# A change to a kernel

A Trainium2 kernel in Tile. Each change is traced through the code before it is run; then its result is given, and at the end why.

## The inputs

From the reference program:

~~~python
D_MODEL = 2048
BATCH = 1
SEQ = 512
DEPTH = 1
DEC_BATCH = 8
DEC_SEQ = 8
PAST_LEN = 4096
PAGE_SIZE = 128
CONV_WIDTH = D_MODEL // 4
CONV_K = 3
ATT_WIDTH = D_MODEL // 4
ATT_HEADS_PER_GROUP = 4
ATT_HEAD_DIM = ATT_WIDTH // ATT_HEADS_PER_GROUP
DIL_GROUPS = ((128, 1), (512, 4), (2048, 16))
N_DIL = len(DIL_GROUPS)
N_ATT_HEADS = N_DIL * ATT_HEADS_PER_GROUP
POOL_WIDTH = D_MODEL - CONV_WIDTH - ATT_WIDTH
POOL_WINDOWS = (2, 4, 8, 16)
POOL_GROUP = POOL_WIDTH // len(POOL_WINDOWS)
POOL_BUF = max(POOL_WINDOWS) - 1
A_COLS = 3 * CONV_WIDTH
B_COLS = N_DIL * 3 * ATT_WIDTH
IN_COLS = A_COLS + B_COLS + POOL_WIDTH
D_FF = ((8 * D_MODEL // 3 + 127) // 128) * 128
FFN_CONV_K = 3
RMS_EPS = 1e-6
kernel_name = "hymba_conv_dilattn_pool_decoder_step"
_drawn_inputs = setup_inputs
def setup_inputs(seed: int = 0) -> dict:
    key = jax.random.key(seed)
    ks = jax.random.split(key, 24)
    f32 = jnp.float32
    def nrm(k, shape, s):
        return jax.random.normal(k, shape, f32) * s
    hh, dh = ATT_HEADS_PER_GROUP, ATT_HEAD_DIM
    return {
        "x_prompt": nrm(ks[0], (BATCH, SEQ, D_MODEL), 1.0),
        "x_sample": nrm(ks[1], (DEC_BATCH, DEC_SEQ, D_MODEL), 1.0),
        "cache_kv_w128": nrm(ks[2], (DEPTH, DEC_BATCH, min(DIL_GROUPS[0][0], PAST_LEN), 2, hh, dh), 1.0),
        "cache_kv_w512": nrm(ks[3], (DEPTH, DEC_BATCH, min(DIL_GROUPS[1][0], PAST_LEN), 2, hh, dh), 1.0),
        "cache_kv_w2048": nrm(ks[4], (DEPTH, DEC_BATCH, min(DIL_GROUPS[2][0], PAST_LEN), 2, hh, dh), 1.0),
        "state_conv_a": nrm(ks[5], (DEPTH, DEC_BATCH, CONV_K - 1, CONV_WIDTH), 1.0),
        "state_pool": nrm(ks[6], (DEPTH, DEC_BATCH, POOL_BUF, POOL_WIDTH), 1.0),
        "state_ffn_conv": nrm(ks[7], (DEPTH, DEC_BATCH, FFN_CONV_K - 1, D_FF), 1.0),
        "norm1": 1.0 + nrm(ks[8], (DEPTH, D_MODEL), 0.05),
        "w_in": nrm(ks[9], (DEPTH, D_MODEL, IN_COLS), D_MODEL ** -0.5),
        "conv_a_w": nrm(ks[10], (DEPTH, CONV_K, CONV_WIDTH), CONV_K ** -0.5),
        "w_out": nrm(ks[11], (DEPTH, D_MODEL, D_MODEL), D_MODEL ** -0.5),
        "pool_w": nrm(ks[12], (DEPTH, len(POOL_WINDOWS), POOL_GROUP, POOL_GROUP), POOL_GROUP ** -0.5),
        "pool_scale": 1.0 + nrm(ks[13], (DEPTH, POOL_WIDTH), 0.1),
        "norm2": 1.0 + nrm(ks[14], (DEPTH, D_MODEL), 0.05),
        "w_gate": nrm(ks[15], (DEPTH, D_MODEL, D_FF), D_MODEL ** -0.5),
        "w_up": nrm(ks[16], (DEPTH, D_MODEL, D_FF), D_MODEL ** -0.5),
        "ffn_conv_w": nrm(ks[17], (DEPTH, FFN_CONV_K, D_FF), FFN_CONV_K ** -0.5),
        "w_down": nrm(ks[18], (DEPTH, D_FF, D_MODEL), D_FF ** -0.5),
        "final_norm": 1.0 + nrm(ks[19], (D_MODEL,), 0.05),
    }
def setup_inputs(seed=0):
    import zlib
    import numpy as np
    out = dict(_drawn_inputs(seed))
    spreads = {}
    factors = {}
    for name, (base, spread) in spreads.items():
        noise = np.random.default_rng([zlib.crc32(name.encode()), seed]).standard_normal(out[name].shape)
        drawn = base * np.exp(spread * noise) if base else spread * noise
        out[name] = __import__('jax').numpy.asarray(drawn.astype(out[name].dtype))
    for name, factor in factors.items():
        out[name] = (out[name] * factor).astype(out[name].dtype)
    return out
~~~

## The kernel

This version passes the check below. Parts that the changes do not touch are left out, as marked.

~~~python
import math
from contextlib import ExitStack
import numpy as np
import concourse.bass as bass
import concourse.tile as tile
from concourse import mybir
from concourse.masks import make_identity
from concourse._compat import with_exitstack
F32 = mybir.dt.float32
F32R = mybir.dt.float32r
AF = mybir.ActivationFunctionType
ALU = mybir.AluOpType
AX = mybir.AxisListType
P = 128
D = 2048
KD = D // P
NP = 512
NB = 8
NT = 8
HALF = 288
TOK = 2 * HALF
DFF = 5504
NF = DFF // P
EPS = 1e-6
ATT0 = 1536
POOL0 = 6144
DILS = ((128, 1), (512, 4), (2048, 16))
POOLW = (2, 4, 8, 16)
EA = 2 + NP + NB * 10
EC = 15 + NP + NB * 23
# ... lines 31 to 36 stand in the diff
    c = np.zeros((P, C_END), np.float32)
    p = np.arange(P)
    r, ii = p // 32, p % 32
    q = (4 * ii + r)[:, None]
    d = q + 128 - np.arange(256)[None, :]
    c[:, C_G0:C_G0 + 256] = np.where((d >= 0) & (d <= 128), d * gs[0], FAR)
    step = ii[:, None] + 96 - np.arange(224)[None, :]
    c[:, C_G12:C_G12 + 224] = np.where(step >= 0, 4 * step * gs[1], FAR)
    c[:, C_G12 + 224:C_G12 + 448] = np.where((step >= 0) & (step % 4 == 0), 4 * step * gs[2], FAR)
    b, t = np.arange(64) // 8, np.arange(64) % 8
# ... lines 47 to 53 left out
    for g, (_, dil) in enumerate(DILS):
# ... lines 55 to 57 left out
    c[0:64, C_S:C_S + 576] = ds
    c[:, C_F:C_F + 32] = (p % 32)[:, None] == np.arange(32)[None, :]
    c[:, C_R:C_R + 16] = 1.0 / (np.arange(16) + 1.0)
    return c
@with_exitstack
def decoder_step(ctx: ExitStack, tc, I, O):
    nc = tc.nc
    dma = nc.sync.dma_start
    PS = bass.MemoryType.PSUM
    cp = ctx.enter_context(tc.tile_pool(name="const", bufs=1))
    sl = ctx.enter_context(tc.tile_pool(name="slots", bufs=1))
# ... lines 69 to 83 stand in the diff
    def eslot_raw(tag, n):
        return sl.tile([P, n], F32, tag=tag, bufs=SLOT_BUFS[tag], name=nm(tag))
# ... lines 86 to 103 stand in the diff
        nc.vector.tensor_sub(lo[:, :n], dst, hi[:, :n].bitcast(F32))
        return hi, lo
    def wunit(w, k0, nk, c0):
        return wload(w[k0 * P:(k0 + nk) * P, c0:c0 + P].rearrange("(k p) c -> p k c", p=P), nk * P,
                     (("p (k c) -> p k c",), dict(k=nk)))
    def mm3(acc, wh, wl, xt, first, last):
        for h in range(2):
            xh = xt[:, 0, h * HALF:(h + 1) * HALF]
            xl = xt[:, 1, h * HALF:(h + 1) * HALF]
            o = acc[:, h, :HALF]
            nc.tensor.matmul(o, wh, xh, start=first, stop=False)
            nc.tensor.matmul(o, wh, xl, start=False, stop=False)
            nc.tensor.matmul(o, wl, xh, start=False, stop=last)
    def project(w, c0, xs, order):
        acc = acc_tile()
# ... lines 119 to 128 stand in the diff
            nc.scalar.activation(dst[0], src, AF.Copy)
            nc.vector.tensor_sub(dst[1], src, dst[0].bitcast(F32))
        else:
            nc.scalar.activation(dst[0], src, AF.Copy, scale=scale)
            nc.vector.scalar_tensor_tensor(dst[1], src, scale, dst[0].bitcast(F32),
                                           op0=ALU.mult, op1=ALU.subtract)
    def rsqrt(mk, ss, out):
        v, t = mk(), mk()
        nc.vector.tensor_scalar(v, ss, 1.0 / D, EPS, op0=ALU.mult, op1=ALU.add)
# ... lines 138 to 143 left out
    def prm(t):
        return t[:, 0:NP]
    def smp(t):
        return t[:, NP:TOK]
    def smp_bt(t):
        return t[:, NP:TOK].rearrange("p (b t) -> p b t", b=NB)
    def halves(t):
        return t.rearrange("p (h t) -> p h t", h=2)
# ... lines 152 to 155 left out
    with tc.tile_pool(name="ph0", bufs=1) as p0:
# ... lines 157 to 171 left out
        pv = ps_tile()
# ... lines 173 to 177 left out
        for c in range(4):
            if c:
                load_x(c)
            for kk in range(4):
                k = c * 4 + kk
                xt = slot("xs")
                xr = p0.tile([P, TOK], F32, tag="xr", bufs=3, name=nm("xr"))
                for js in ((0, 1, 2), (3, 4)):
                    pt = ps_tile()
# ... lines 187 to 211 left out
        for j in range(5):
            n = P if j < 4 else 64
            pt = ps_tile()
            src = r1p[:, j:j + 1] if j < 4 else r1s
            nc.tensor.transpose(pt[:, :n], src.to_broadcast([n, P]), ident[:n, :n])
            nc.vector.tensor_copy(rstd1[:, j * P:j * P + n], pt[:, :n])
    allk = list(range(KD))
    y_d = [dp.tile([P, TOK], F32, name=f"yd{k}") for k in range(KD)]
    p1 = ctx.enter_context(ExitStack())
    at = p1.enter_context(tc.tile_pool(name="att", bufs=1))
    T576 = 8
    def t576():
        return at.tile([P, TOK], F32, tag="t576", bufs=T576, name=nm("t576"))
    pm = at.tile([P, 1696], F32, name="pm")
    nc.gpsimd.memset(pm, 0.0)
    caches = [I["cache_kv_w128"][0], I["cache_kv_w512"][0], I["cache_kv_w2048"][0]]
    kvp = [O[2][0, 0], O[4][0, 0], O[6][0, 0]]
# ... lines 229 to 274 stand in the diff
                                 k[0][:, off - P + c0:off + P], start=True, stop=True, tile_position=(0, 32 * r))
            for g in (1, 2):
                for r in range(4):
                    nc.tensor.matmul(s[32 * r:32 * r + 32, 128 + g * P:128 + (g + 1) * P],
                                     q[g][:, off + r:off + P:4], class_view(k[g], r),
                                     start=True, stop=True, tile_position=(0, 32 * r))
            sb = at.tile([P, 512], F32, tag="sb", bufs=2, name=nm("sb"))
            nc.vector.scalar_tensor_tensor(sb[:, c0:256], cst[:, C_G0 + c0:C_G0 + 256], ch, s[:, c0:256],
                                           op0=ALU.mult, op1=ALU.add)
            tb = cst[:, C_G12:C_G12 + 448].rearrange("p (g x) -> p g x", g=2)[:, :, 96 - 32 * T:224 - 32 * T]
            nc.vector.scalar_tensor_tensor(sb[:, 256:].rearrange("p (g x) -> p g x", g=2), tb, ch,
                                           s[:, 256:].rearrange("p (g x) -> p g x", g=2),
                                           op0=ALU.mult, op1=ALU.add)
            mx = at.tile([P, 1], F32, tag="mx", bufs=3, name=nm("mx"))
            nc.vector.tensor_reduce(mx, sb[:, c0:], axis=AX.X, op=ALU.max, negate=True)
            l = at.tile([P, 1], F32, tag="l", bufs=3, name=nm("l"))
# ... lines 291 to 297 stand in the diff
            nc.scalar.copy(pT[:, c0:], pt[:, c0:])
            o = ps_tile()
            for a in range(c0 // P, 4):
                for r in range(4):
                    va = vn[0][:, T - 1 + a, :] if a < 2 else vn[a - 1][:, r, :]
                    nc.tensor.matmul(o[32 * r:32 * r + 32, :P], pT[:, a * P + 32 * r:a * P + 32 * r + 32], va,
                                     start=a == c0 // P, stop=a == 3, tile_position=(0, 32 * r))
            ob = at.tile([P, P], F32, tag="ob", bufs=2, name=nm("ob"))
            nc.scalar.activation(ob, o[:, :P], AF.Copy, scale=rl)
            ot = ps_tile()
# ... lines 308 to 334 stand in the diff
                        qb = eslot_raw("eq", 1024)
# ... lines 336 to 342 stand in the diff
                        qv = qb.rearrange("p (a r d) -> p a r d", r=nk, d=P)
                    else:
                        qv = qb.rearrange("p (r d) -> p r d", d=P)
# ... lines 346 to 369 stand in the diff
            nc.tensor.transpose(pc[:64, 192 + g * 64:256 + g * 64], ss[:, 384 + g * 64:448 + g * 64],
                                ident[:64, :64])
        pts = at.tile([P, 192], F32, tag="pts", bufs=1, name=nm("pts"))
# ... lines 373 to 379 stand in the diff
            for tt in range(2):
                nc.gpsimd.tensor_copy(
                    pmx[:, :, 32:164].rearrange("p b (r x) -> p b r x", x=33)[:, :, :, 4 * tt],
# ... lines 383 to 490 stand in the diff
            acc = acc_tile()
            for kk in range(2):
                mm3(acc, hi[:, kk * P:(kk + 1) * P], lo[:, kk * P:(kk + 1) * P], dsl[kk], kk == 0, kk == 1)
# ... lines 494 to 551 stand in the diff
            for g, rows in ((2, 51), (1, 63), (0, 60)):
                win = DILS[g][0]
                n = win - 8
                for a in range(0, n, rows):
                    e_ = min(n, a + rows)
                    yield (kvs[g][b, a:e_].rearrange("r v h d -> (r v h d)"),
                           caches[g][b, a + 8:e_ + 8].rearrange("r v h d -> (r v h d)"))
    pieces = list(roll_pieces())
    TOTAL_STEPS = 16 + 2 * NF + 16 * len(CHUNKS)
    done = [0, 0]
# ... lines 562 to 586 stand in the diff
        nc.vector.tensor_add(halves(x), acc, halves(xr))
        sq = ssq if m == 0 else tmp()
# ... lines 589 to 599 stand in the diff
    rstd2 = tp.tile([P, TOK], F32, name="rstd2")
    ssb = tmp()
# ... lines 602 to 607 stand in the diff
    for j in range(3):
        nc.tensor.transpose(pf[:, j * NF:(j + 1) * NF], fr[:, j, :], ident[:NF, :NF])
    nc.vector.tensor_copy(fcw.rearrange("p j f -> p (j f)"), pf[:, :3 * NF])
    sf = I["state_ffn_conv"][0].rearrange("b r c -> (b r) c")
    f0 = 0
    for ci, nf in enumerate(CHUNKS):
        hn = tp.tile([P, P], F32, tag="hn", bufs=1, name=nm("hn"))
        for f in range(nf):
            dma(hn[f * 16:(f + 1) * 16, :], sf[:, (f0 + f) * P:(f0 + f + 1) * P])
        hp = ps_tile()
        nc.tensor.transpose(hp[:, :nf * 16], hn[:nf * 16, :], ident[:nf * 16, :nf * 16])
        ht = tp.tile([P, 7, 16], F32, tag="ht", bufs=2, name=nm("ht"))
        nc.scalar.copy(ht[:, :nf, :], hp[:, :nf * 16].rearrange("p (f r) -> p f r", r=16))
        nst = tp.tile([P, 7 * 18], F32, tag="nst", bufs=2, name=nm("nst"))
        acts = []
        for f in range(nf):
            ff = f0 + f
            acc = project(w_g, ff * P, h2, allk)
# ... lines 626 to 628 left out
            ev = ext_a(e)
            nc.gpsimd.tensor_copy(ev[:, :, 0:2], ht[:, f, :].rearrange("p (b r) -> p b r", b=NB))
            evac(e[:, 2:2 + NP], ev[:, :, 2:10], acc, rstd2)
            lasts = e[:, NP:NP + 90].rearrange("p (a x) -> p a x", x=10)[:, :, 0:2]
# ... lines 633 to 635 left out
            L = EA - 2
# ... lines 637 to 646 left out
            acc = project(w_u, ff * P, h2, allk)
# ... lines 648 to 653 left out
        sp = ps_tile()
        nc.tensor.transpose(sp[:18 * nf, :P], nst[:, :18 * nf], ident)
        so = tp.tile([P, P], F32, tag="so3", bufs=1, name=nm("so3"))
        nc.scalar.copy(so[:18 * nf, :], sp[:18 * nf, :P])
        cs = slice(f0 * P, (f0 + nf) * P)
        for f in range(nf):
            fs = slice((f0 + f) * P, (f0 + f + 1) * P)
            dma(O[12][0, 0][:, fs], so[2 * f:2 * f + 2, :])
            dma(O[13][0].rearrange("b r c -> (b r) c")[:, fs], so[2 * nf + 16 * f:2 * nf + 16 * f + 16, :])
        for m in range(KD):
            acc = acc_tile()
            hi, lo = wunit(w_d, f0, nf, m * P)
            for f in range(nf):
                mm3(acc, hi[:, f * P:(f + 1) * P], lo[:, f * P:(f + 1) * P], acts[f], f == 0, f == nf - 1)
            nc.vector.tensor_add(halves(x1[m]), acc[:, :, :HALF], halves(x1[m]))
# ... lines 669 to 675 stand in the diff
        dma(gb[c], I["final_norm"][c * 1024:(c + 1) * 1024].partition_broadcast(P))
    yp, ys = O[0][0], O[1].rearrange("b t d -> (b t) d")
    for j in range(5):
        n = P if j < 4 else 64
        outs = [sl.tile([P, 1024], F32, tag="xs", bufs=16, name=nm("fo")) for _ in range(2)]
        sq4 = tp.tile([P, 4], F32, tag="sq4", bufs=2, name=nm("sq4"))
        for c in range(4):
            pt = ps_tile()
            for a in range(4):
                x = x1[c * 4 + a]
                src = x[:, j * P:(j + 1) * P] if j < 4 else smp(x)
# ... lines 687 to 697 left out
        dst = yp[j * P:(j + 1) * P] if j < 4 else ys
# ... lines 699 to 705 left out
         (1, 1, 15, 1024), (1, 8, 15, 1024), (1, 1, 2, 5504), (1, 8, 2, 5504)]
def kernel(**inputs):
    import concourse.bacc as _bacc
    from concourse.bass_utils import run_bass_kernel_spmd as _run
    nc = _bacc.Bacc("TRN2", target_bir_lowering=False, num_devices=1, dynamic_dma_scratch_size=1024)
    arrays, I, O = {}, {}, []
    for name in _INS + ["consts"]:
        a = np.ascontiguousarray(inputs[name]) if name != "consts" else shape_constants()
        arrays[f"in_{name}_dram"] = a
# ... lines 715 to 721 stand in the diff
~~~

## The check

Each version is built for the chip and then run in the instruction-level simulator with its race detector on. The run must end, and the outputs must be finite and agree with the reference within bounds. A version can fail by a data race, a semaphore race, a deadlock, NaN or inf, wrong values, a read of memory that it has not written, or a refusal by the build. The simulator fills memory that was never written with NaN and refuses most reads of bytes that still belong to an earlier tile. Tile gives a tile its slot at its first write; tiles of one tag take their slots in the order in which the code first writes them, while other ready work may be reordered; a deadlock over slots is found when the kernel is built.

## Change 1, to the kernel above

~~~diff
--- before.py
+++ after.py
@@ -31,6 +31,9 @@
 SC = 128 ** -0.5
 FAR = 1e36
 CHUNKS = (6, 6, 6, 6, 6, 6, 5, 2)
+RATE_MAIN = (2.4, 3.0)
+RATE_TAIL = (3.0, 3.5)
+HEAD_MIX = (0, 3, 3)
 C_G0, C_G12, C_S, C_F, C_R, C_END = 0, 256, 704, 1280, 1312, 1328
 def shape_constants():
     gs = [2.0 ** (-8.0 * (4 * g + 1) / 12.0) for g in range(3)]
@@ -69,15 +72,16 @@
     wp = ctx.enter_context(tc.tile_pool(name="weights", bufs=3))
     dp = ctx.enter_context(tc.tile_pool(name="spill", bufs=1, space=bass.MemoryType.DRAM))
     pacc = ctx.enter_context(tc.tile_pool(name="pacc", bufs=2, space=PS))
-    pss = ctx.enter_context(tc.tile_pool(name="pss", bufs=4, space=PS))
+    pss = ctx.enter_context(tc.tile_pool(name="pss", bufs=1, space=PS))
     uid = [0]
     def nm(s):
         uid[0] += 1
         return f"{s}_{uid[0]}"
     def acc_tile():
         return pacc.tile([P, 2, 512], F32, tag="acc", name=nm("acc"))
-    def ps_tile():
-        return pss.tile([P, 512], F32, tag="ps", name=nm("ps"))
+    PS_BUFS = {"ps": 2, "s": 1, "pt": 1}
+    def ps_tile(tag="ps"):
+        return pss.tile([P, 512], F32, tag=tag, bufs=PS_BUFS[tag], name=nm(tag))
     SLOT_BUFS = {"xs": 16, "ek": 2, "ev": 3, "eq": 1}
     def slot(tag):
         return sl.tile([P, 2, TOK], F32R, tag=tag, bufs=SLOT_BUFS[tag], name=nm(tag))
@@ -86,18 +90,21 @@
     ident = cp.tile([P, P], F32, name="ident")
     make_identity(nc, ident)
     cst = cp.tile([P, C_END], F32, name="cst")
-    ones = cp.tile([P, P], F32, name="ones")
-    nc.gpsimd.memset(ones, 1.0)
     vec = cp.tile([P, 68], F32, name="vec")
-    fcw = cp.tile([P, 3, NF], F32, name="fcw")
     rstd1 = cp.tile([P, TOK], F32, name="rstd1")
     G1, G2, CAW, PSC = 0, 16, 32, 44
     def col(i):
         return vec[:, i:i + 1]
+    last_w = [None]
+    def dma_paced(out, in_):
+        i = dma(out, in_)
+        tc.add_manual_dep(i.ins, last_w[0].ins.name,
+                          mybir.DependencyInfo(mybir.DependencyClass.NoSync, mybir.DependencyReason.DATA),
+                          reason="paced by the weights")
     def wload(src, n, view=None):
         raw = wp.tile([P, 1024], F32, tag="wr", name=nm("wr"))
         dst = raw[:, :n]
-        dma(dst if view is None else dst.rearrange(*view[0], **view[1]), src)
+        last_w[0] = dma(dst if view is None else dst.rearrange(*view[0], **view[1]), src)
         hi = wp.tile([P, 1024], F32R, tag="wh", name=nm("wh"))
         lo = wp.tile([P, 1024], F32R, tag="wl", name=nm("wl"))
         nc.scalar.activation(hi[:, :n], dst, AF.Copy)
@@ -119,10 +126,11 @@
         n = len(order)
         for u in range(0, n, 8):
             ks = order[u:u + 8]
-            hi, lo = wunit(w, ks[0], len(ks), c0)
+            k0 = min(ks)
+            hi, lo = wunit(w, k0, len(ks), c0)
             for j, k in enumerate(ks):
-                mm3(acc, hi[:, j * P:(j + 1) * P], lo[:, j * P:(j + 1) * P], xs[k],
-                    u + j == 0, u + j == n - 1)
+                ws = slice((k - k0) * P, (k - k0 + 1) * P)
+                mm3(acc, hi[:, ws], lo[:, ws], xs[k], u + j == 0, u + j == n - 1)
         return acc[:, :, :HALF]
     def split_sb(dst, src, scale=None):
         if scale is None:
@@ -229,46 +237,37 @@
     kvs = [O[3][0], O[5][0], O[7][0]]
     def class_view(t, r):
         return t[:, r:NP:4]
-    def natural_prompt(t, g, kv, h, blocks):
+    def natural(g, h, k, v, vd):
+        for kv, t in ((0, k), (1, v)):
+            blocks = [3] if g == 0 and kv == 0 else [0, 1, 2, 3]
+            pt = ps_tile()
+            for a in blocks:
+                src = t[:, a * P:(a + 1) * P] if g == 0 else class_view(t, a)
+                nc.tensor.transpose(pt[:, a * P:(a + 1) * P], src, ident)
+            b0 = blocks[0]
+            n = at.tile([P, 4, P], F32, tag=("kn", "vn")[kv], bufs=(1, 4)[kv], name=nm("nat"))
+            nc.scalar.copy(n[:, b0:, :], pt[:, b0 * P:].rearrange("p (a d) -> p a d", d=P))
+            if g == 0:
+                dma(kvp[0][:, kv, h, :], n[:, 3, :])
+            else:
+                dma(kvp[g][:, kv, h, :].rearrange("(i r) d -> i r d", r=4), n)
         pt = ps_tile()
-        for a in blocks:
-            if g == 0:
-                src = t[:, a * P:(a + 1) * P]
-            else:
-                src = class_view(t, a)
-            nc.tensor.transpose(pt[:, a * P:(a + 1) * P], src, ident)
-        b0 = blocks[0]
-        n = at.tile([P, 4, P], F32, tag="kn" if kv == 0 else "vn", bufs=2 if kv == 0 else 4, name=nm("nat"))
-        nc.scalar.copy(n[:, b0:, :], pt[:, b0 * P:].rearrange("p (a d) -> p a d", d=P))
-        if g == 0:
-            dma(kvp[0][:, kv, h, :], n[:, 3, :])
-        else:
-            dma(kvp[g][:, kv, h, :].rearrange("(i r) d -> i r d", r=4), n)
+        nc.tensor.transpose(pt[:64, 0:P], smp(k), ident)
+        nc.tensor.transpose(pt[:64, P:2 * P], smp(v), ident)
+        ns = at.tile([64, 2 * P], F32, tag="ns", bufs=2, name=nm("ns"))
+        nc.scalar.copy(ns, pt[:64, :2 * P])
+        win = DILS[g][0]
+        for kv in range(2):
+            dma(kvs[g][:, win - 8:win, kv, h, :], ns[:, kv * P:(kv + 1) * P])
+        dma(vd[:, g, :], ns[:, P:])
         return n
-    def natural_sample(t, tag, bufs):
-        pt = ps_tile()
-        nc.tensor.transpose(pt[:64, :P], smp(t), ident)
-        n = at.tile([64, P], F32, tag=tag, bufs=bufs, name=nm(tag))
-        nc.scalar.copy(n, pt[:64, :P])
-        return n
-    def rows_out(n, g, kv, h):
-        win = DILS[g][0]
-        dma(kvs[g][:, win - 8:win, kv, h, :], n)
     qbn = [0]
-    def att_head(h, q, k, vT):
-        ch = -(2.0 ** (-8.0 * h / 12.0))
-        vn, vs = [], []
-        for g in range(3):
-            vn.append(natural_prompt(vT[g], g, 1, h, [0, 1, 2, 3]))
-            n = natural_sample(vT[g], "vns", 4)
-            rows_out(n, g, 1, h)
-            vs.append(n)
-            natural_prompt(k[g], g, 0, h, [3] if g == 0 else [0, 1, 2, 3])
-            rows_out(natural_sample(k[g], "kns", 2), g, 0, h)
-        yb = at.tile([P, TOK], F32, tag="yb", bufs=2, name=nm("yb"))
+    slope = [-(2.0 ** (-8.0 * h / 12.0)) for h in range(4)]
+    def att_prompt(h, q, k, vn, yb):
+        ch = slope[h]
         for T in range(4):
             off = T * P
-            s = ps_tile()
+            s = ps_tile("s")
             c0 = 128 if T == 0 else 0
             for r in range(4):
                 nc.tensor.matmul(s[32 * r:32 * r + 32, c0:256], q[0][:, off + r:off + P:4],
@@ -291,7 +290,7 @@
             nc.scalar.activation(sb[:, c0:], sb[:, c0:], AF.Exp, bias=mx, scale=1.0, accum_out=l)
             rl = at.tile([P, 1], F32, tag="rl", bufs=3, name=nm("rl"))
             nc.vector.reciprocal(rl, l)
-            pt = ps_tile()
+            pt = ps_tile("pt")
             for a in range(c0 // P, 4):
                 nc.tensor.transpose(pt[:, a * P:(a + 1) * P], sb[:, a * P:(a + 1) * P], ident)
             pT = at.tile([P, 512], F32, tag="pT", bufs=2, name=nm("pT"))
@@ -308,27 +307,38 @@
             nc.tensor.transpose(ot[:, :P], ob, ident)
             nc.vector.tensor_copy(yb[:, off:off + P].rearrange("p (i r) -> p r i", r=4),
                                   ot[:, :P].rearrange("p (r i) -> p r i", r=4))
-        qd = []
+    def sample_new(h, q, k):
+        sn = ps_tile()
         for g in range(3):
-            n = natural_sample(q[g], "qns", 2)
-            d = dp.tile([64, P], F32, name=nm("qd"))
-            dma(d, n)
-            qd.append(d)
-        st = at.tile([P, 3, NB, NT], F32, tag="st", bufs=1, name=nm("st"))
+            nc.tensor.matmul(sn[:64, g * 64:(g + 1) * 64], smp(q[g]), smp(k[g]), start=True, stop=True)
+        snb = at.tile([64, 192], F32, tag="snb", bufs=2, name=nm("snb"))
+        nc.vector.scalar_tensor_tensor(snb, cst[:64, C_S + 384:C_S + 576], slope[h], sn[:64, :192],
+                                       op0=ALU.mult, op1=ALU.add)
+        pt = ps_tile()
         for g in range(3):
+            nc.tensor.transpose(pt[:64, g * P:(g + 1) * P], smp(q[g]), ident)
+        qn = at.tile([64, 3 * P], F32, tag="qn", bufs=1, name=nm("qn"))
+        nc.scalar.copy(qn, pt[:64, :3 * P])
+        qd = dp.tile([64, 3, P], F32, name=nm("qd"))
+        dma(qd.rearrange("r g d -> r (g d)"), qn)
+        return snb, qd
+    def cache_rows(t, g, kv, h, b0, per):
+        ka = caches[g][b0:b0 + per, :, kv, h, :]
+        if g == 0:
+            dma_paced(t[:, :per * P].rearrange("p (b d) -> p b d", b=per), ka.rearrange("b i d -> i b d"))
+        elif g == 1:
+            for b in range(per):
+                dma_paced(t[:, b * 512:(b + 1) * 512].rearrange("p (r d) -> p r d", r=4),
+                          ka[b].rearrange("(i r) d -> i r d", r=4))
+        else:
+            dma_paced(t.rearrange("p (r d) -> p r d", r=8), ka[0].rearrange("(i r) d -> i r d", r=16)[:, 0:8, :])
+    def sample_scores(h, qd, st):
+        for g in (2, 1, 0):
             nk = (1, 4, 8)[g]
             per = 8 // nk
             for b0 in range(0, NB, per):
                 kt = eslot_raw("ek", 1024)
-                ka = caches[g][b0:b0 + per, :, 0, h, :]
-                if g == 0:
-                    dma(kt.rearrange("p (b d) -> p b d", b=8), ka.rearrange("b i d -> i b d"))
-                elif g == 1:
-                    for b in range(per):
-                        dma(kt[:, b * 512:(b + 1) * 512].rearrange("p (r d) -> p r d", r=4),
-                            ka[b].rearrange("(i r) d -> i r d", r=4))
-                else:
-                    dma(kt.rearrange("p (r d) -> p r d", r=8), ka[0].rearrange("(i r) d -> i r d", r=16)[:, 0:8, :])
+                cache_rows(kt, g, 0, h, b0, per)
                 for b in range(per):
                     qbn[0] += 1
                     if qbn[0] % 3 == 0:
@@ -336,7 +346,8 @@
                     else:
                         qb = at.tile([P, 1024], F32, tag="qb", bufs=2, name=nm("qb"))
                     bb = b0 + b
-                    dma(qb, qd[g][bb * 8:(bb + 1) * 8, :].rearrange("t d -> (t d)").partition_broadcast(P))
+                    dma_paced(qb.rearrange("p (t d) -> p t d", d=P),
+                              qd[bb * 8:(bb + 1) * 8, g, :].partition_broadcast(P))
                     kb = kt[:, b * nk * P:(b + 1) * nk * P].rearrange("p (r d) -> p r d", r=nk)
                     if nk < 8:
                         kb = kb.unsqueeze(1).to_broadcast([P, 8 // nk, nk, P])
@@ -346,24 +357,25 @@
                     nc.gpsimd.tensor_mul(qv, qv, kb)
                     nc.vector.tensor_reduce(st[:, g, bb, :], qb.rearrange("p (t d) -> p t d", d=P),
                                             axis=AX.X, op=ALU.add)
+                    yield
+    pmx = pm.rearrange("p (b x) -> p b x", x=424)
+    def sample_values(h, st, snb, vd, yb):
         sa = ps_tile()
         for g in range(3):
             nc.tensor.transpose(sa[:64, g * P:(g + 1) * P], st[:, g].rearrange("p b t -> p (b t)"), ident)
-        sn = ps_tile()
-        for g in range(3):
-            nc.tensor.matmul(sn[:64, g * 64:(g + 1) * 64], smp(q[g]), smp(k[g]),
-                             start=True, stop=True)
         ss = at.tile([64, 576], F32, tag="ss", bufs=1, name=nm("ss"))
-        nc.vector.scalar_tensor_tensor(ss[:, :384], cst[:64, C_S:C_S + 384], ch, sa[:64, :384],
+        nc.vector.scalar_tensor_tensor(ss[:, :384], cst[:64, C_S:C_S + 384], slope[h], sa[:64, :384],
                                        op0=ALU.mult, op1=ALU.add)
-        nc.vector.scalar_tensor_tensor(ss[:, 384:], cst[:64, C_S + 384:C_S + 576], ch, sn[:64, :192],
-                                       op0=ALU.mult, op1=ALU.add)
+        nc.gpsimd.tensor_copy(ss[:, 384:], snb)
         mx = at.tile([64, 1], F32, tag="mxs", bufs=2, name=nm("mx"))
         nc.vector.tensor_reduce(mx, ss, axis=AX.X, op=ALU.max, negate=True)
         l = at.tile([64, 1], F32, tag="ls", bufs=2, name=nm("l"))
         nc.scalar.activation(ss, ss, AF.Exp, bias=mx, scale=1.0, accum_out=l)
         nc.vector.reciprocal(l, l)
         nc.vector.tensor_scalar(ss, ss, l, None, op0=ALU.mult)
+        vs = at.tile([64, 3, P], F32, tag="vs", bufs=1, name=nm("vs"))
+        dma_paced(vs, vd)
+        yield
         pc = ps_tile()
         for g in range(3):
             nc.tensor.transpose(pc[:, g * 64:(g + 1) * 64], ss[:, g * P:(g + 1) * P], ident[:64, :64])
@@ -373,7 +385,6 @@
         ptn = at.tile([64, 192], F32, tag="ptn", bufs=1, name=nm("ptn"))
         nc.scalar.copy(pts, pc[:, :192])
         nc.scalar.copy(ptn, pc[:64, 192:384])
-        pmx = pm.rearrange("p (b x) -> p b x", x=424)
         for rd in range(2):
             pr = [pts[:, g * 64 + rd * 32:g * 64 + rd * 32 + 32] for g in range(3)]
             nc.gpsimd.tensor_copy(pmx[:, :, 0:8], pr[0].rearrange("p (b t) -> p b t", b=4))
@@ -383,108 +394,140 @@
                     pr[1].rearrange("p (b a r) -> p b a r", b=4, a=2)[:, :, tt, :])
             nc.gpsimd.tensor_copy(pmx[:, :, 160:424].rearrange("p b (t x) -> p b t x", x=33)[:, :, :, 0],
                                   pr[2].rearrange("p (b t) -> p b t", b=4))
-            o = ps_tile()
-            cnt = [0]
-            def pv(lhsT, rhs):
-                i = cnt[0]
-                j = i % 4
-                nc.tensor.matmul(o[32 * j:32 * j + 32, :P], lhsT, rhs, start=i < 4, stop=i >= 51,
-                                 tile_position=(0, 32 * j), skip_group_check=True)
-                cnt[0] += 1
-            for g in range(3):
-                pv(ptn[:, g * 64 + rd * 32:g * 64 + rd * 32 + 32], vs[g])
-            for g in range(3):
+            yield
+            ob = at.tile([P, P], F32, tag="os", bufs=1, name=nm("os"))
+            first = True
+            for g in (2, 1, 0):
                 nk = (1, 4, 8)[g]
                 per = (4, 2, 1)[g]
                 base = (0, 1, 5)[g]
                 for c in range(0, 4, per):
-                    b0 = rd * 4 + c
                     vt = eslot_raw("ev", 1024)
-                    va = caches[g][b0:b0 + per, :, 1, h, :]
-                    if g == 0:
-                        dma(vt[:, :512].rearrange("p (b d) -> p b d", b=4), va.rearrange("b i d -> i b d"))
-                    elif g == 1:
-                        for b in range(per):
-                            dma(vt[:, b * 512:(b + 1) * 512].rearrange("p (r d) -> p r d", r=4),
-                                va[b].rearrange("(i r) d -> i r d", r=4))
-                    else:
-                        dma(vt.rearrange("p (r d) -> p r d", r=8),
-                            va[0].rearrange("(i r) d -> i r d", r=16)[:, 0:8, :])
+                    cache_rows(vt, g, 1, h, rd * 4 + c, per)
+                    terms = []
                     for b in range(per):
                         for r in range(nk):
                             po = (c + b) * 416 + (base + r) * 32
-                            pv(pm[:, po:po + 32], vt[:, (b * nk + r) * P:(b * nk + r + 1) * P])
-            ob = at.tile([P, P], F32, tag="ob", bufs=2, name=nm("ob"))
-            nc.scalar.copy(ob, o[:, :P])
+                            terms.append((pm[:, po:po + 32], vt[:, (b * nk + r) * P:(b * nk + r + 1) * P]))
+                    if g == 0:
+                        terms += [(ptn[:, e * 64 + rd * 32:e * 64 + rd * 32 + 32], vs[:, e, :]) for e in range(3)]
+                    o = ps_tile()
+                    for i, (lhsT, rhs) in enumerate(terms):
+                        j = i % 4
+                        nc.tensor.matmul(o[32 * j:32 * j + 32, :P], lhsT, rhs, start=i < 4, stop=i >= len(terms) - 4,
+                                         tile_position=(0, 32 * j), skip_group_check=True)
+                    if first:
+                        nc.vector.tensor_copy(ob, o[:, :P])
+                    else:
+                        nc.vector.tensor_add(ob, o[:, :P], ob)
+                    first = False
+                    yield
             ot = ps_tile()
             nc.tensor.matmul(ot[:, :32], ob, cst[:, C_F:C_F + 32], start=True, stop=True)
             nc.vector.tensor_copy(yb[:, NP + rd * 32:NP + rd * 32 + 32], ot[:, :32])
         dma(y_d[4 + h], yb)
+    scores, values = [], []
+    clock = [0, 0.0, 0.0]
+    hooks = {}
+    def post(delay, fn):
+        hooks.setdefault(clock[0] + delay, []).append(fn)
+    def pump(queue, due):
+        while due >= 1 and queue:
+            try:
+                next(queue[0][0])
+                due -= 1
+            except StopIteration:
+                queue.pop(0)[1]()
+        return min(due, 1.0)
+    def step(rs, rv):
+        for fn in hooks.pop(clock[0], []):
+            fn()
+        clock[1] = pump(scores, clock[1] + rs)
+        clock[2] = pump(values, clock[2] + rv)
+        clock[0] += 1
     def in_proj(c0):
         return project(w_in, c0, xk, allk)
-    for h in range(4):
-        q, k, v = [], [], []
+    def evac(prompt, sample, acc, r):
+        nc.vector.tensor_mul(prompt[:, 0:HALF], acc[:, 0, :], r[:, 0:HALF])
+        nc.vector.tensor_mul(prompt[:, HALF:NP], acc[:, 1, 0:NP - HALF], r[:, HALF:NP])
+        nc.vector.tensor_mul(sample, acc[:, 1, NP - HALF:].rearrange("p (b t) -> p b t", b=NB), smp_bt(r))
+    def head_tiles(h):
+        q, k, vn = [], [], []
+        vd = dp.tile([64, 3, P], F32, name=nm("vd"))
         for g in range(3):
-            for s, dst in enumerate((q, k, v)):
+            for s in range(3):
                 acc = in_proj(ATT0 + g * 1536 + s * 512 + h * P)
                 t = t576()
                 if s == 0:
                     nc.vector.scalar_tensor_tensor(halves(t), acc, SC, halves(rstd1), op0=ALU.mult, op1=ALU.mult)
+                    q.append(t)
                 else:
                     nc.vector.tensor_mul(halves(t), acc, halves(rstd1))
-                dst.append(t)
-        att_head(h, q, k, v)
-    def evac(prompt, sample, acc, r):
-        nc.vector.tensor_mul(prompt[:, 0:HALF], acc[:, 0, :], r[:, 0:HALF])
-        nc.vector.tensor_mul(prompt[:, HALF:NP], acc[:, 1, 0:NP - HALF], r[:, HALF:NP])
-        nc.vector.tensor_mul(sample, acc[:, 1, NP - HALF:].rearrange("p (b t) -> p b t", b=NB), smp_bt(r))
-    sp_state = I["state_pool"][0]
-    pwn = []
-    for u in range(2):
-        pwn.append(None)
+                    if s == 1:
+                        k.append(t)
+                    else:
+                        vn.append(natural(g, h, k[g], t, vd))
+                if (g, s) == (2, 2):
+                    yb = at.tile([P, TOK], F32, tag="yb", bufs=2, name=nm("yb"))
+                    att_prompt(h, q, k, vn, yb)
+                    snb, qd = sample_new(h, q, k)
+                    st = at.tile([P, 3, NB, NT], F32, tag="st", bufs=2, name=nm("st"))
+                    scores.append((sample_scores(h, qd, st),
+                                   lambda: values.append((sample_values(h, st, snb, vd, yb), lambda: None))))
+                yield
     def ext_c(t):
         return t[:, 15 + NP:].rearrange("p (b x) -> p b x", x=23)
-    sp_nat = at.tile([120, 1024], F32, tag="qb", bufs=2, name="sp_nat")
-    dma(sp_nat, sp_state.rearrange("b r c -> (b r) c"))
-    nst = at.tile([P, 8, 15], F32, name="pst_p")
+    npl = at.tile([P, 8, 15], F32, name="npl")
     pw = I["pool_w"][0]
-    for gi, w in enumerate(POOLW):
-        dsl = []
-        for c in range(2):
-            j = gi * 2 + c
-            acc = in_proj(POOL0 + j * P)
-            e = at.tile([P, EC], F32, tag="ec", bufs=3, name=nm("ec"))
-            nc.gpsimd.memset(e[:, 0:15], 0.0)
-            hp = ps_tile()
-            nc.tensor.transpose(hp[:, :120], sp_nat[:, j * P:(j + 1) * P], ident[:120, :120])
-            ev = ext_c(e)
-            nc.scalar.copy(ev[:, :, 0:15], hp[:, :120].rearrange("p (b r) -> p b r", b=NB))
-            evac(e[:, 15:15 + NP], ev[:, :, 15:23], acc, rstd1)
-            nc.gpsimd.tensor_copy(nst[:, j, :], e[:, NP:NP + 15])
-            sst = at.tile([P, 120], F32, tag="ob", bufs=2, name=nm("sst"))
-            nc.gpsimd.tensor_copy(sst.rearrange("p (b r) -> p b r", b=NB), ev[:, :, 8:23])
-            sp = ps_tile()
-            nc.tensor.transpose(sp[:120, :P], sst, ident)
-            so = at.tile([120, P], F32, tag="ob", bufs=2, name=nm("so"))
-            nc.scalar.copy(so, sp[:120, :P])
-            dma(O[11][0].rearrange("b r c -> (b r) c")[:, j * P:(j + 1) * P], so)
-            cur, span = e, 1
-            while span < w:
-                nx = at.tile([P, EC], F32, tag="ec", bufs=3, name=nm("ec"))
-                lo_ = 2 * span - 1
-                nc.gpsimd.tensor_add(nx[:, lo_:], cur[:, lo_:], cur[:, lo_ - span:EC - span])
-                cur, span = nx, span * 2
-            dtl = t576()
-            nc.vector.scalar_tensor_tensor(prm(dtl), cur[:, 15:15 + NP], 1.0 / w, e[:, 15:15 + NP],
-                                           op0=ALU.mult, op1=ALU.subtract)
-            nc.vector.scalar_tensor_tensor(smp_bt(dtl), ext_c(cur)[:, :, 15:23], 1.0 / w, ev[:, :, 15:23],
-                                           op0=ALU.mult, op1=ALU.subtract)
-            hd = at.tile([P, 16], F32, tag="hd", bufs=2, name=nm("hd"))
-            nc.vector.tensor_mul(hd[:, :w - 1], cur[:, 15:14 + w], cst[:, C_R:C_R + w - 1])
-            nc.vector.tensor_sub(dtl[:, 0:w - 1], hd[:, :w - 1], e[:, 15:14 + w])
-            ds_ = slot("ek")
-            split_sb((ds_[:, 0], ds_[:, 1]), dtl)
-            dsl.append(ds_)
+    def state_rows(src, n, outs):
+        sp = ps_tile()
+        nc.tensor.transpose(sp[:n, :P], src, ident)
+        so = at.tile([n, P], F32, tag="so", bufs=1, name=nm("so"))
+        nc.scalar.copy(so, sp[:n, :P])
+        for dst, a, b in outs:
+            dma(dst, so[a:b, :])
+    def pool_tiles():
+        sp_nat = eslot_raw("eq", 1024)
+        dma(sp_nat[:120, :], I["state_pool"][0].rearrange("b r c -> (b r) c"))
+        for gi in (3, 2, 1, 0):
+            w = POOLW[gi]
+            dsl = []
+            for c in range(2):
+                j = gi * 2 + c
+                e = at.tile([P, EC], F32, tag="ec", bufs=3, name=nm("ec"))
+                nc.gpsimd.memset(e[:, 0:15], 0.0)
+                hp = ps_tile()
+                nc.tensor.transpose(hp[:, :120], sp_nat[:120, j * P:(j + 1) * P], ident[:120, :120])
+                ev = ext_c(e)
+                nc.scalar.copy(ev[:, :, 0:15], hp[:, :120].rearrange("p (b r) -> p b r", b=NB))
+                acc = in_proj(POOL0 + j * P)
+                evac(e[:, 15:15 + NP], ev[:, :, 15:23], acc, rstd1)
+                cur, span = e, 1
+                while span < w:
+                    nx = at.tile([P, EC], F32, tag="ec", bufs=3, name=nm("ec"))
+                    lo_ = 2 * span - 1
+                    nc.gpsimd.tensor_add(nx[:, lo_:], cur[:, lo_:], cur[:, lo_ - span:EC - span])
+                    cur, span = nx, span * 2
+                nc.gpsimd.tensor_copy(npl[:, j, :], e[:, NP:NP + 15])
+                sst = at.tile([P, 120], F32, tag="sst", bufs=1, name=nm("sst"))
+                nc.gpsimd.tensor_copy(sst.rearrange("p (b r) -> p b r", b=NB), ev[:, :, 8:23])
+                dtl = t576()
+                nc.vector.scalar_tensor_tensor(prm(dtl), cur[:, 15:15 + NP], 1.0 / w, e[:, 15:15 + NP],
+                                               op0=ALU.mult, op1=ALU.subtract)
+                nc.vector.scalar_tensor_tensor(smp_bt(dtl), ext_c(cur)[:, :, 15:23], 1.0 / w, ev[:, :, 15:23],
+                                               op0=ALU.mult, op1=ALU.subtract)
+                hd = at.tile([P, 16], F32, tag="hd", bufs=2, name=nm("hd"))
+                nc.vector.tensor_mul(hd[:, :w - 1], cur[:, 15:14 + w], cst[:, C_R:C_R + w - 1])
+                nc.vector.tensor_sub(dtl[:, 0:w - 1], hd[:, :w - 1], e[:, 15:14 + w])
+                ds_ = slot("ek")
+                split_sb((ds_[:, 0], ds_[:, 1]), dtl)
+                dsl.append(ds_)
+                rows = O[11][0].rearrange("b r c -> (b r) c")[:, j * P:(j + 1) * P]
+                post(1, lambda sst=sst, rows=rows: state_rows(sst, 120, [(rows, 0, 120)]))
+                if c:
+                    post(1, lambda gi=gi, dsl=dsl: pool_map(gi, dsl))
+                yield
+    def pool_map(gi, dsl):
         for m in range(2):
             hi, lo = wload(pw[gi, :, m * P:(m + 1) * P].rearrange("(k p) c -> p k c", p=P), 256,
                            (("p (k c) -> p k c",), dict(k=2)))
@@ -494,58 +537,95 @@
             z = t576()
             j = gi * 2 + m
             nc.scalar.activation(halves(z), acc[:, :, :HALF], AF.Copy, scale=col(PSC + j))
-            dma(y_d[8 + j], z)
-    sp = ps_tile()
-    nc.tensor.transpose(sp[:120, :P], nst.rearrange("p j r -> p (j r)"), ident)
-    so = at.tile([120, P], F32, tag="ob", bufs=2, name=nm("so"))
-    nc.scalar.copy(so, sp[:120, :P])
-    for j in range(8):
-        dma(O[10][0, 0][:, j * P:(j + 1) * P], so[j * 15:(j + 1) * 15, :])
+            if gi:
+                dma(y_d[8 + j], z)
+            else:
+                late[8 + j] = z
+        if gi == 0:
+            state_rows(npl.rearrange("p j r -> p (j r)"), 120,
+                       [(O[10][0, 0][:, j * P:(j + 1) * P], j * 15, (j + 1) * 15) for j in range(8)])
+    late = {}
     def ext_a(t):
         return t[:, 2 + NP:2 + NP + 80].rearrange("p (b x) -> p b x", x=10)
-    sa_nat = at.tile([16, 512], F32, tag="sb", bufs=2, name="sa_nat")
-    dma(sa_nat, I["state_conv_a"][0].rearrange("b r c -> (b r) c"))
-    nca = at.tile([P, 72], F32, name="nca")
-    ya3 = None
-    for i in range(4):
-        acc = in_proj(i * P)
-        xa = t576()
-        nc.vector.tensor_mul(halves(xa), acc, halves(rstd1))
-        acc = in_proj(1024 + i * P)
-        gc = t576()
-        nc.vector.tensor_mul(halves(gc), acc, halves(rstd1))
-        e = at.tile([P, EA + 8], F32, tag="ec", bufs=3, name=nm("ea"))
-        nc.gpsimd.memset(e[:, 0:2], 0.0)
+    def conv_a_tiles():
+        sa_nat = at.tile([16, 512], F32, tag="sb", bufs=2, name="sa_nat")
+        dma(sa_nat, I["state_conv_a"][0].rearrange("b r c -> (b r) c"))
         hp = ps_tile()
-        nc.tensor.transpose(hp[:, :16], sa_nat[:, i * P:(i + 1) * P], ident[:16, :16])
-        ev = ext_a(e)
-        nc.scalar.copy(ev[:, :, 0:2], hp[:, :16].rearrange("p (b r) -> p b r", b=NB))
-        nc.gpsimd.tensor_mul(e[:, 2:2 + NP], prm(xa), prm(gc))
-        nc.gpsimd.tensor_mul(ev[:, :, 2:10], smp_bt(xa), smp_bt(gc))
-        lasts = e[:, NP:NP + 90].rearrange("p (a x) -> p a x", x=10)[:, :, 0:2]
-        nc.gpsimd.tensor_copy(nca[:, 2 * i:2 * i + 2], e[:, NP:NP + 2])
-        nc.gpsimd.tensor_copy(nca[:, 8 + 16 * i:24 + 16 * i].rearrange("p (b r) -> p b r", r=2), lasts[:, 1:, :])
-        L = EA - 2
-        cu = at.tile([P, EA], F32, tag="ec", bufs=3, name=nm("cu"))
-        nc.scalar.activation(cu[:, :L], e[:, 0:L], AF.Copy, scale=col(CAW + i))
-        for jj in (1, 2):
-            nc.vector.scalar_tensor_tensor(cu[:, :L], e[:, jj:jj + L], col(CAW + 4 * jj + i), cu[:, :L],
-                                           op0=ALU.mult, op1=ALU.add)
-        cr = t576()
-        nc.gpsimd.tensor_mul(prm(cr), cu[:, 0:NP], prm(rstd1))
-        nc.gpsimd.tensor_mul(smp_bt(cr), cu[:, NP + 2:NP + 82].rearrange("p (b x) -> p b x", x=10)[:, :, 0:8],
-                             smp_bt(rstd1))
-        acc = in_proj(512 + i * P)
-        ya = t576()
-        nc.vector.tensor_mul(halves(ya), acc, halves(cr))
-        dma(y_d[i], ya)
-    sp = ps_tile()
-    nc.tensor.transpose(sp[:72, :P], nca, ident)
-    so = at.tile([72, P], F32, tag="ob", bufs=2, name=nm("so"))
-    nc.scalar.copy(so, sp[:72, :P])
-    dma(O[8][0, 0].rearrange("r (i c) -> i r c", c=P), so[0:8, :])
-    for i in range(4):
-        dma(O[9][0].rearrange("b r c -> (b r) c")[:, i * P:(i + 1) * P], so[8 + 16 * i:24 + 16 * i, :])
+        for i in range(4):
+            nc.tensor.transpose(hp[:, 16 * i:16 * i + 16], sa_nat[:, i * P:(i + 1) * P], ident[:16, :16])
+        ha = at.tile([P, 64], F32, name="ha")
+        nc.scalar.copy(ha, hp[:, :64])
+        nca = at.tile([P, 72], F32, name="nca")
+        for i in range(4):
+            acc = in_proj(i * P)
+            xa = t576()
+            nc.vector.tensor_mul(halves(xa), acc, halves(rstd1))
+            yield
+            acc = in_proj(1024 + i * P)
+            gc = t576()
+            nc.vector.tensor_mul(halves(gc), acc, halves(rstd1))
+            e = at.tile([P, EA + 8], F32, tag="ec", bufs=3, name=nm("ea"))
+            nc.gpsimd.memset(e[:, 0:2], 0.0)
+            ev = ext_a(e)
+            nc.gpsimd.tensor_copy(ev[:, :, 0:2], ha[:, 16 * i:16 * i + 16].rearrange("p (b r) -> p b r", b=NB))
+            nc.gpsimd.tensor_mul(e[:, 2:2 + NP], prm(xa), prm(gc))
+            nc.gpsimd.tensor_mul(ev[:, :, 2:10], smp_bt(xa), smp_bt(gc))
+            lasts = e[:, NP:NP + 90].rearrange("p (a x) -> p a x", x=10)[:, :, 0:2]
+            nc.gpsimd.tensor_copy(nca[:, 2 * i:2 * i + 2], e[:, NP:NP + 2])
+            nc.gpsimd.tensor_copy(nca[:, 8 + 16 * i:24 + 16 * i].rearrange("p (b r) -> p b r", r=2), lasts[:, 1:, :])
+            L = EA - 2
+            cu = at.tile([P, EA], F32, tag="ec", bufs=3, name=nm("cu"))
+            nc.scalar.activation(cu[:, :L], e[:, 0:L], AF.Copy, scale=col(CAW + i))
+            for jj in (1, 2):
+                nc.vector.scalar_tensor_tensor(cu[:, :L], e[:, jj:jj + L], col(CAW + 4 * jj + i), cu[:, :L],
+                                               op0=ALU.mult, op1=ALU.add)
+            cr = t576()
+            nc.gpsimd.tensor_mul(prm(cr), cu[:, 0:NP], prm(rstd1))
+            nc.gpsimd.tensor_mul(smp_bt(cr), cu[:, NP + 2:NP + 82].rearrange("p (b x) -> p b x", x=10)[:, :, 0:8],
+                                 smp_bt(rstd1))
+            yield
+            acc = in_proj(512 + i * P)
+            ya = t576()
+            nc.vector.tensor_mul(halves(ya), acc, halves(cr))
+            dma(y_d[i], ya)
+            if i == 3:
+                outs = [(O[8][0, 0].rearrange("r (i c) -> i r c", c=P), 0, 8)]
+                outs += [(O[9][0].rearrange("b r c -> (b r) c")[:, i * P:(i + 1) * P], 8 + 16 * i, 24 + 16 * i)
+                         for i in range(4)]
+                post(1, lambda: state_rows(nca, 72, outs))
+            yield
+    def take(gen, n):
+        for _ in range(n):
+            if next(gen, gen) is gen:
+                return
+            step(*rate[0])
+    rate = [(0.0, 0.0)]
+    ca, cc = conv_a_tiles(), pool_tiles()
+    take(head_tiles(0), 9)
+    for h in range(1, 4):
+        rate[0] = RATE_MAIN
+        ht = head_tiles(h)
+        take(ca, HEAD_MIX[h - 1])
+        take(ht, 9)
+    rate[0] = RATE_TAIL
+    take(ca, 12)
+    take(cc, 8)
+    while hooks or scores or values:
+        step(2.0, 4.0)
+    for _ in list(ca) + list(cc):
+        pass
+    order = [0, 1, 2, 3, 4, 5, 6, 7, 14, 15, 12, 13, 10, 11, 8, 9]
+    ytag = ["ev"] * 3 + ["xs"] * 13
+    htag = ["ek", "ek", "eq"] + ["xs"] * 3 + ["ev"] * 3 + ["xs"] * 7
+    yk = {}
+    for n_, k in enumerate(order):
+        yk[k] = slot(ytag[n_])
+        if k in late:
+            yr = late[k]
+        else:
+            yr = wp.tile([P, 1024], F32, tag="wr", name=nm("wr"))[:, :TOK]
+            dma(yr, y_d[k])
+        split_sb((yk[k][:, 0], yk[k][:, 1]), yr)
     p1.close()
     def roll_pieces():
         for b in range(NB):
@@ -562,25 +642,17 @@
     def roll():
         done[0] += 1
         while done[1] < len(pieces) and done[1] * (TOTAL_STEPS - 12) < done[0] * len(pieces):
-            dma(*pieces[done[1]])
+            dma_paced(*pieces[done[1]])
             done[1] += 1
     x1p = ctx.enter_context(tc.tile_pool(name="x1", bufs=1))
     tp = ctx.enter_context(tc.tile_pool(name="ph3", bufs=1))
     w_out = I["w_out"][0]
     def tmp():
         return tp.tile([P, TOK], F32, tag="tmp", bufs=6, name=nm("tmp"))
-    order = list(range(8, 16)) + list(range(0, 8))
-    etags = ["ek", "ek", "ev", "ev", "ev", "eq"]
-    yk = {}
-    for n_, k in enumerate(order):
-        yk[k] = slot(etags[n_] if n_ < 6 else "xs")
-        yr = tmp()
-        dma(yr, y_d[k])
-        split_sb((yk[k][:, 0], yk[k][:, 1]), yr)
     x1, h2 = [], []
     ssq = tp.tile([P, TOK], F32, tag="ssq", bufs=1, name="ssq")
     for m in range(KD):
-        xr = tmp()
+        xr = wp.tile([P, 1024], F32, tag="wr", name=nm("wr"))[:, :TOK]
         dma(xr, xraw_d[m])
         acc = project(w_out, m * P, yk, order)
         x = x1p.tile([P, TOK], F32, name=f"x1_{m}")
@@ -589,11 +661,13 @@
         nc.scalar.activation(sq, x, AF.Square)
         if m:
             nc.gpsimd.tensor_add(ssq, ssq, sq)
-        hh = slot("xs" if m < 6 or m >= 12 else etags[m - 6])
+        hh = slot(htag[m])
         split_sb((hh[:, 0], hh[:, 1]), x, col(G2 + m))
         x1.append(x)
         h2.append(hh)
         roll()
+    ones = tp.tile([P, P], F32, name="ones")
+    nc.gpsimd.memset(ones, 1.0)
     sqp = acc_tile()
     for h in range(2):
         nc.tensor.matmul(sqp[:, h, :HALF], ones, ssq[:, h * HALF:(h + 1) * HALF], start=True, stop=True)
@@ -602,6 +676,7 @@
     nc.scalar.copy(halves(ssb), sqp[:, :, :HALF])
     rsqrt(tmp, ssb, rstd2)
     w_g, w_u, w_d = I["w_gate"][0], I["w_up"][0], I["w_down"][0]
+    fcw = tp.tile([P, 3, NF], F32, name="fcw")
     fr = tp.tile([NF, 3, P], F32, name="fr")
     dma(fr, I["ffn_conv_w"][0].rearrange("j (f p) -> f j p", p=P))
     pf = ps_tile()
@@ -669,7 +744,7 @@
             roll()
         f0 += nf
     while done[1] < len(pieces):
-        dma(*pieces[done[1]])
+        dma_paced(*pieces[done[1]])
         done[1] += 1
     gb = [sl.tile([P, 1024], F32, tag="xs", bufs=16, name=nm("gb")) for _ in range(2)]
     for c in range(2):
@@ -715,7 +790,7 @@
         I[name] = nc.dram_tensor(f"in_{name}_dram", a.shape, mybir.dt.from_np(a.dtype), kind="ExternalInput").ap()
     for i, shape in enumerate(_OUTS):
         O.append(nc.dram_tensor(f"out_{i}_dram", shape, F32, kind="ExternalOutput").ap())
-    with tile.TileContext(nc) as tc:
+    with tile.TileContext(nc, schedule_with_timeline_sim=True) as tc:
         decoder_step(tc, I, O)
     r = _run(nc, [arrays], core_ids=[0])
     return tuple(r.results[0][f"out_{i}_dram"] for i in range(len(_OUTS)))
~~~

### Trace

1. Hunks in order.
 - Constants: `RATE_MAIN`, `RATE_TAIL`, `HEAD_MIX`.
 - `pss`: tags ps/s/pt with 2/1/1 bufs, plus `pacc`.
 - `ones` and `fcw` move to `tp`; `dma_paced` and `last_w` are new.
 - `project` uses `k0 = min(ks)`.
 - `natural` merges the old helpers (kn 1, vn 4, ns 2).
 - `att_prompt` uses tags s and pt; `sample_new` gives `snb` and `qd`.
 - `sample_scores` is a generator (ek, eq, qb).
 - `sample_values` is a generator (ev, vs, os, ps).
 - `pump`/`step`/`post` form a clock.
 - `head_tiles`, `pool_tiles`, `conv_a_tiles` are generators; `pool_map` is delayed by `post(1, ...)`; `late` keeps two t576 tiles.
 - `yk` is loaded before `p1.close()`; new `order` and `htag`.
 - Roll DMAs are paced; the timeline scheduler is switched on.

2. PSUM banks. `acc` is [P,2,512] fp32, 4 KiB, two buffers: 4 banks. `pss` has 2+1+1 = 4 banks. The total is 8, which the Trainium skill's PSUM page gives per partition. It fits.

3. `project`. The new `order` has units `[0..7]` and `[14,15,12,13,10,11,8,9]`. The second has `k0 = 8`; k=14 takes columns 6*128..7*128 of the unit. All eight chunks 8..15 are loaded, so the slices are right. `start` is at u+j = 0 and `stop` at 15. Closed.

4. `dma_paced` needs `last_w[0]` set. The first paced DMA is in `sample_scores` or `sample_values`, pumped after head 0's `in_proj`, which runs `wload`. The edge points to an earlier instruction, so this alone makes no cycle.

5. `sample_values` partial sums. For g=2 each `vt` has 8 terms: `start=i < 4`, `stop=i >= 4`. For g=1, per=2 and nk=4 give 8. For g=0 there are 4 + 3 = 7 terms: j = 0,1,2,3,0,1,2, stops at i >= 3, covering j=3,0,1,2. Every column group is started once and stopped. Groups j write different 32-partition quadrants, which the skill's PSUM page states are independent zero regions. `ob` is first written by `tensor_copy` under `first`. Closed.

6. `pmx` is defined before `sample_values` runs, and `late` before the hooks run. The lambda in `head_tiles` closes over the locals of one generator per head, so `h`, `st`, `yb` are that head's. Closed.

7. The `eq` ring has one buffer. `pool_tiles` begins with `sp_nat = eslot_raw("eq", 1024)` and reads it in each tile's `nc.tensor.transpose(hp[:, :120], sp_nat[...` through tile (gi=0,c=1). `sample_scores` also takes `eq` when `qbn[0] % 3 == 0`. Question: is a score with an `eq` tile coded after `sp_nat` while pool tiles remain?

8. Counting scores. A head gives 3*8 = 24 yields, 96 in all.
 - Head 0 runs at rate (0,0) and is queued at its ninth tile.
 - Steps are then numbered from head 1. Head 1 is queued at step 9, head 2 at step 9+3+9 = 21, head 3 at step 21+3+9 = 33.
 - At 2.4 a step: step 1 does 2 (rest 0.4), step 2 does 2 (0.8), step 3 does 3 (0.2). Step 10 reaches 24, step 20 reaches 48, step 30 reaches 72.
 - Step 31 meets StopIteration, the queue is empty, and `min(due, 1.0)` leaves 1.0. Step 32 again leaves 1.0.
 - Step 33: due 3.4, three scores of head 3, total 75, rest 0.4.
 A rounding slip of one score at step 30 is absorbed at step 31, ending at the same clipped 1.0.

9. Tail. `take(ca, 12)`: `conv_a_tiles` yields 12 times and 6 were consumed by `HEAD_MIX`, so 6 steps remain; the seventh `next` returns without a step. At rate 3.0 each does 3: total 93, rest 0.4. Then `take(cc, 8)`: the first `next` codes `sp_nat`, tile (3,0) and its `ds_`. The following step has due 3.4 and codes scores 94, 95, 96. Since 96 % 3 == 0, score 96 takes `eq`, after `sp_nat`.

10. What score 96 holds. For g=0, `per` = 8, so one `kt = eslot_raw("ek", 1024)` is made at score 89 and read by `kb` in scores 89 to 96. It cannot be released before score 96 multiplies. That needs `qb` in `eq`, which needs the release of `sp_nat`, which needs the hp transpose of tile (0,1).

11. Does `ek` allow the pool to reach tile (0,1)? `ek` has 2 slots. `kt` holds one; `ds_` of (3,0) takes the other. `ds_` of (3,1) needs a third slot. `ds_` of (3,0) is released only after `pool_map(3)`, whose `mm3(acc, ..., dsl[kk], ...)` needs both `dsl[0]` and `dsl[1]`. So `ds_` (3,1) waits for `kt`, and `pool_map(3)` cannot finish before score 96.

12. Could the later pool tiles overtake `pool_map(3)`? It is posted at (3,1) and coded in the step after (2,0), before (2,1). Its two accumulators (m=0, m=1) precede the accumulator of (2,1) in the `acc` tag. With kk=0 each can start on `dsl[0]`, but neither can finish; they hold both `acc` slots, or keep their turn in the order. `in_proj` for (2,1) therefore gets no accumulator, and `evac` never fills e(2,1).

13. Could hp of (0,1) still run, as it needs only `sp_nat` and a `ps` slot? `state_rows` for (2,1) is coded after tile (1,0) and before (1,1). Its `sp` is a `ps` tile, transposing `sst`, which is copied from e(2,1), never complete. The `ps` tiles after it are first written in code order, so hp of (1,1), (0,0) and (0,1) wait behind it. Separately, e(1,0) follows the `nx` tiles of (2,1) in tag `ec`, and those read the unfilled e(2,1).

14. The cycle: score 96's `qb` → release of `sp_nat` → hp(0,1) → `ps` order behind `sp` of (2,1) → e(2,1) → acc(2,1) → `pool_map(3)` → `ds_`(3,1) → `ek` slot of `kt` → score 96. Reordering other ready work cannot break it, since each link is a data dependence, a full ring or the order within a tag.

15. Remaining places. `sst` with one buffer is written for tile n+1 before the delayed `state_rows` of tile n is coded; that read depends on nothing from tile n+1 except an earlier hp in `ps`, so by itself it closes. `late` keeps two of 8 t576 tiles, read before `p1.close()`. The SBUF total cannot be formed from the printed lines: `p0` and the FFN phase have omitted parts.

16. Weighing. Numerics, banks and names close. The `eq`/`ek` cycle follows from fixed Python counts, independent of timing, and is found when slots are assigned during the build. A space refusal cannot be ruled out but has no support. The forecast is a deadlock over slots.

Verdict before the run: it deadlocks (chance of passing: 4 in 100).

### Result

The version deadlocked.

~~~text
DeadlockException: Deadlock detected!
Tile eq_1047_8317 (needed by I-8318, InstDMACopy from kernel.py::100) is waiting for a slot of tag 'eq' of pool 'slots' (bufs=1); all of that tag's slots are held by eq_1025_8161.
Tile ev_1110_8714 (needed by I-8715, InstDMACopy from kernel.py::100) is waiting for a slot of tag 'ev' of pool 'slots' (bufs=3); all of that tag's slots are held by ev_1076_8494, ev_1078_8506, ev_1108_8702.
Tile acc_1118_8757 (needed by I-8764, InstMatmult from kernel.py::121) is waiting for a slot of tag 'acc' of pool 'pacc' (bufs=2); all of that tag's slots are held by acc_1101_8664, acc_1106_8686.
Tile wh_1147_8985 (needed by I-8987, InstActivation from kernel.py::110) is waiting for a slot of tag 'wh' of pool 'weights' (bufs=3); all of that tag's slots are held by wh_1120_8760, wh_1123_8814, wh_1144_8931.
Tile wr_1178_9160 (needed by I-9161, InstDMACopy from kernel.py::107) is waiting for a slot of tag 'wr' of pool 'weights' (bufs=3); all of that tag's slots are held by wr_1146_8983, wr_1157_9061, wr_1162_9083.
If the tiles on a line above must be live at the same time, raise bufs= for their tag or give some of them another tag.
  line 793, in kernel: with tile.TileContext(nc, schedule_with_timeline_sim=True) as tc:
~~~

## Trying a fix

Steps 7 to 14 already found this fault. In the message, `eq_1025_8161` is `sp_nat`, holding the only `eq` slot, and `eq_1047_8317` is score 96's `qb`. The waits on `ev`, `acc`, `wh` and `wr` follow. `sp_nat` needs a slot outside that one-buffer ring.

~~~diff
--- before.py
+++ after.py
@@ -488,5 +488,5 @@
             dma(dst, so[a:b, :])
     def pool_tiles():
-        sp_nat = eslot_raw("eq", 1024)
+        sp_nat = at.tile([P, 1024], F32, tag="qb", bufs=2, name=nm("sp_nat"))
         dma(sp_nat[:120, :], I["state_pool"][0].rearrange("b r c -> (b r) c"))
         for gi in (3, 2, 1, 0):
~~~

`sp_nat` takes one of two `qb` slots. Scores 94 and 95, the last users of `qb`, follow each other through the other slot, and score 96 gets `eq` after score 93. Then `kt` frees `ek` for `ds_` (3,1) and `pool_map(3)` can finish. Tile sizes and buffer counts stay unchanged. A second fault in the later phases, where `yk`, `htag` and two `ps` buffers meet, remains the main risk; traced orders there close, so passing is likelier than not. Chance of passing: 77 in 100.

The patched version passed the check.

The run confirms that moving `sp_nat` to `qb` cures the fault for the check; the patched version was not run on a chip. Keeping `eq` from score 96 at `qbn[0] % 3 == 0` would be another way; it was not run. Steps 7 to 10 found the fault, but the `ek` link of steps 11 to 14 is no part of it. The try's sentence that `kt` frees `ek` for `ds_` (3,1) is therefore false: in the failed build `ds_` (3,1) did not wait for `kt`, as the hindsight shows. The forecast's "traced orders there close" is too strong: the trace follows no slot order of `yk` and `htag`.

## Why change 1 failed

The rule comes from the check's text: tiles of one tag are first written in code order, and a tile takes its slot at that write. A later tile of a one-buffer tag must therefore wait for the last use of the tile before it, and that use must not wait for the later tile. Before the change each `att_head` call coded all its scores before any pool code, and `sp_nat` stood under `qb` with two buffers.

On a chip. The build stops while the instructions are being ordered, so no program exists and nothing reaches a chip.

The trace in hindsight. Steps 7 to 10 decided it: the fixed counts put score 96 after `sp_nat` in the one-buffer `eq` ring. Step 13 picks a later blocker, `sp` of (2,1). Head 3's `sa` already stops the `ps` order sooner, because it is coded in the step after tile (3,1) and needs the `st` that score 96 completes. Step 11 is false: once `split_sb` has filled it, `ds_` (3,0) is read only by the `kk` = 0 products of both `m`, which need `dsl[0]` and the two `acc` slots but not `dsl[1]`. It can be released before `ds_` (3,1) is written, which then takes its slot. The message bears this out. `nm` numbers the names in code order, and `acc_1101` and `acc_1106` are the accumulators of `pool_map(3)`. All three held `wh` tiles have higher numbers, so the weights of `pool_map(3)` were released and its products were already scheduled. Step 12's "neither can finish" and the `ek` link in steps 14 and 16 fall with step 11. The accumulators stay held because `z` follows `dtl` of (2,0) in the order of `t576`, and that `dtl` waits, through hp of (2,0) in the `ps` order, for `sa`. The pass of the patched version, which keeps every tile size and buffer count, settles the space doubt of step 15.

To carry over. When interleaved code shares a tag, here one with a single buffer, count the steps to see whether a tile that finds every slot of the tag held is coded between the holders' first writes and their last reads. Then check whether each holder's last use must wait, for example through data, a full ring or another tag's order, for the blocked tile.
